# A change to a kernel

A Trainium2 kernel in raw Bass for eight cores. Each change is traced through the code before it is run; then its result is given, and at the end why.

## The inputs

From the reference program:

~~~python
D_MODEL = 1024
BATCH = 8
SEQ = 2048
DEPTH = 1
MLA_HEADS = D_MODEL // 128
QK_NOPE_DIM = 64
QK_ROPE_DIM = 32
V_HEAD_DIM = 64
Q_LORA_RANK = 3 * D_MODEL // 8
KV_LORA_RANK = D_MODEL // 4
MLA_WIDTH = MLA_HEADS * V_HEAD_DIM
CONV_CHANNELS = D_MODEL - MLA_WIDTH
CONV_WIDTH = 31
ROPE_THETA = 10000.0
Q_BLOCK = 128
N_EXPERTS = 16
CAPACITY_FACTOR = 2
D_FF_EXPERT = 2 * D_MODEL
IN_COLS = Q_LORA_RANK + KV_LORA_RANK + QK_ROPE_DIM + 2 * CONV_CHANNELS
DEEPNORM_ALPHA = (2.0 * DEPTH) ** 0.25
DEEPNORM_BETA = (8.0 * DEPTH) ** -0.25
LN_EPS = 1e-5
RMS_EPS = 1e-6
def setup_inputs(seed: int = 0) -> dict:
    key = jax.random.key(seed)
    ks = jax.random.split(key, 24)
    f32 = jnp.float32
    L = DEPTH
    def nrm(k, shape, scale):
        return jax.random.normal(k, shape, f32) * scale
    def gain(k, shape):
        return 1.0 + 0.02 * jax.random.normal(k, shape, f32)
    x = jax.random.normal(ks[0], (BATCH, SEQ, D_MODEL), f32)
    offsets = jax.random.randint(ks[1], (BATCH, 1), 0, 64, dtype=jnp.int32)
    positions = jnp.arange(SEQ, dtype=jnp.int32)[None, :] + offsets
    return {
        "x": x,
        "positions": positions,
        "emb_ln_g": gain(ks[2], (D_MODEL,)),
        "emb_ln_b": nrm(ks[3], (D_MODEL,), 0.02),
        "w_in": nrm(ks[4], (L, D_MODEL, IN_COLS), D_MODEL ** -0.5),
        "q_norm_g": gain(ks[5], (L, Q_LORA_RANK)),
        "w_qb": nrm(ks[6], (L, Q_LORA_RANK, MLA_HEADS * (QK_NOPE_DIM + QK_ROPE_DIM)), Q_LORA_RANK ** -0.5),
        "kv_norm_g": gain(ks[7], (L, KV_LORA_RANK)),
        "w_kvb": nrm(ks[8], (L, KV_LORA_RANK, MLA_HEADS * (QK_NOPE_DIM + V_HEAD_DIM)), KV_LORA_RANK ** -0.5),
        "conv_w": nrm(ks[9], (L, CONV_WIDTH, CONV_CHANNELS), CONV_WIDTH ** -0.5),
        "conv_b": nrm(ks[10], (L, CONV_CHANNELS), 0.02),
        "conv_ln_g": gain(ks[11], (L, CONV_CHANNELS)),
        "conv_ln_b": nrm(ks[12], (L, CONV_CHANNELS), 0.02),
        "w_o": nrm(ks[13], (L, MLA_WIDTH + CONV_CHANNELS, D_MODEL), D_MODEL ** -0.5 * DEEPNORM_BETA),
        "ln1_g": gain(ks[14], (L, D_MODEL)),
        "ln1_b": nrm(ks[15], (L, D_MODEL), 0.02),
        "w_router": nrm(ks[16], (L, D_MODEL, N_EXPERTS), D_MODEL ** -0.5),
        "w_gate": nrm(ks[17], (L, N_EXPERTS, D_MODEL, D_FF_EXPERT), D_MODEL ** -0.5),
        "w_up": nrm(ks[18], (L, N_EXPERTS, D_MODEL, D_FF_EXPERT), D_MODEL ** -0.5),
        "w_down": nrm(ks[19], (L, N_EXPERTS, D_FF_EXPERT, D_MODEL), D_FF_EXPERT ** -0.5 * DEEPNORM_BETA),
        "ln2_g": gain(ks[20], (L, D_MODEL)),
        "ln2_b": nrm(ks[21], (L, D_MODEL), 0.02),
    }
~~~

## The kernel

This version passes the check below. Parts that the changes do not touch are left out, as marked.

~~~python
import contextlib
import numpy as np
import ml_dtypes
import concourse.bass as bass
import concourse.mybir as mybir
from concourse.bass_utils import run_bass_kernel_spmd
F32 = mybir.dt.float32
BF16 = mybir.dt.bfloat16
I32 = mybir.dt.int32
AF = mybir.ActivationFunctionType
ALU = mybir.AluOpType
AX = mybir.AxisListType
S = 2048
D = 1024
NT = 16
H = 8
E = 16
# ... lines 18 to 20 left out
LN_EPS = 1e-5
RMS_EPS = 1e-6
# ... lines 23 to 26 left out
FG = 512
NCH = FF // FG
FPC = FG // 128
NWB = 5
PRE = [c for c in range(E * NCH) if c % 16 in (2, 5, 8, 11, 14)]
class Arena:
    LO = 16512
    HI = 229344
    def __init__(self, nc):
        self.nc = nc
        self.free = [(self.LO, self.HI)]
# ... lines 38 to 52 stand in the diff
                return t
        raise RuntimeError("SBUF arena out of memory for %s (%d bytes) free=%s" % (name, nbytes, self.free))
    def release(self, *tiles):
        for t in tiles:
            self.pending.append(self.live.pop(id(t)))
    def flush(self):
        segs = sorted(self.free + self.pending)
        self.pending = []
        out = []
        for lo, hi in segs:
            if lo == hi:
                continue
            if out and out[-1][1] == lo:
                out[-1] = (out[-1][0], hi)
            else:
                out.append((lo, hi))
        self.free = out
def build():
    nc = bass.Bass("TRN2", target_bir_lowering=False)
    ar = Arena(nc)
    st = contextlib.ExitStack()
    def sem(name):
        return st.enter_context(nc.semaphore(name))
    def din(name, shape, dtype=F32):
# ... lines 77 to 82 stand in the diff
    qg_d = din("q_norm_g", [128, 3])
    wqb_d = din("w_qb", [384, 768])
    kvg_d = din("kv_norm_g", [128, 2])
    wkvb_d = din("w_kvb", [256, 1024])
    cw_d = din("conv_w", [128, 4 * 31])
    cb_d = din("conv_b", [128, 4])
    clg_d = din("conv_ln_g", [128, 4])
    clb_d = din("conv_ln_b", [128, 4])
    wo_d = din("w_o", [D, D])
    g1_d = din("ln1_g", [128, D])
    b1_d = din("ln1_b", [128, D])
    wr_d = din("w_router", [D, E])
    g1pk_d = din("ln1_g_pk", [128, 8])
    b1pk_d = din("ln1_b_pk", [128, 8])
    wgu_d = din("w_gu", [E * NCH, 128, 16 * FG])
    wd_d = din("w_down", [E * NCH, 128, FPC * D])
    g2_d = din("ln2_g", [128, D])
    b2_d = din("ln2_b", [128, D])
    c_identf_d = din("c_identf", [128, 128])
    c_identb_d = din("c_identb", [128, 128], BF16)
    c_iota_d = din("c_iota", [128, 256])
    c_ustr_d = din("c_ustr", [128, 128], BF16)
# ... lines 105 to 109 left out
    wgu_s = nc.dram_tensor("w_gu_bf16", [len(PRE), 128, 16 * FG], BF16).ap()
    wd_s = nc.dram_tensor("w_down_bf16", [len(PRE), 128, FPC * D], BF16).ap()
    pst = [nc.alloc_psum_tensor("ps%d" % i, [128, 1024], F32) for i in range(4)]
    def bank(i):
        return pst[i // 2][:, (i % 2) * 512:(i % 2 + 1) * 512]
    def bankb(i):
        return pst[i // 2].bitcast(BF16)[:, (i % 2) * 1024:(i % 2 + 1) * 1024]
    def gate(e, ends):
        for s_, v_ in ends:
            e.wait_ge(s_, v_)
    def ln_tiles(nm, nrot):
        return [dict(st=ar.alloc(nm + "st", [128, 2, 6], F32), mv=ar.alloc(nm + "mv", [128, 2], F32), sd=ar.alloc(nm + "sd", [128, 1], F32),
                     rs=ar.alloc(nm + "rs", [128, 1], F32), nm=ar.alloc(nm + "nm", [128, 1], F32)) for _ in range(nrot)]
    def ln_free(lst):
        for d_ in lst:
            ar.release(d_["st"], d_["mv"], d_["sd"], d_["rs"], d_["nm"])
    identf = ar.alloc("identf", [128, 128], F32)
    identb = ar.alloc("identb", [128, 128], BF16)
    onesf = ar.alloc("onesf", [128, 128], F32)
    onesb = ar.alloc("onesb", [128, 128], BF16)
    iota_c = ar.alloc("iota_c", [128, 256], F32)
    ustr = ar.alloc("ustr", [128, 128], BF16)
    epsln = ar.alloc("epsln", [128, 1], F32)
    epsrms = ar.alloc("epsrms", [128, 1], F32)
    wq_f = ar.alloc("wq_f", [128, 3, 768], F32)
    wkv_f = ar.alloc("wkv_f", [128, 2, 1024], F32)
    qg = ar.alloc("qg", [128, 3], F32)
    kvg = ar.alloc("kvg", [128, 2], F32)
    Wq2 = ar.alloc("Wq2", [128, 3, 8, 128], BF16)
    Wk2 = ar.alloc("Wk2", [128, 2, 8, 64], BF16)
# ... lines 140 to 145 stand in the diff
    rt1 = ar.alloc("rt1", [128, 512], F32)
# ... lines 147 to 232 stand in the diff
            sc = qg[:, k:k + 1]
            e.tensor_scalar(out=Wq2[:, k, :, 64:96], in0=src[:, :, 64:96], scalar1=sc, scalar2=None, op0=ALU.mult).then_inc(dve_wp, 1)
            e.tensor_scalar(out=Wq2[:, k, :, 0:64], in0=src[:, :, 0:64], scalar1=sc, scalar2=None, op0=ALU.mult).then_inc(dve_wp, 1)
            e.tensor_scalar(out=Wq2[:, k, :, 96:112], in0=src[:, :, 80:96], scalar1=sc, scalar2=-1.0, op0=ALU.mult, op1=ALU.mult).then_inc(dve_wp, 1)
            e.tensor_scalar(out=Wq2[:, k, :, 112:128], in0=src[:, :, 64:80], scalar1=sc, scalar2=None, op0=ALU.mult).then_inc(dve_wp, 1)
        for k in range(2):
            src = wkv_f[:, k, :].rearrange("p (h c) -> p h c", c=128)
            sc = kvg[:, k:k + 1]
            e.tensor_scalar(out=Wk2[:, k, :, :], in0=src[:, :, 0:64], scalar1=sc, scalar2=None, op0=ALU.mult).then_inc(dve_wp, 1)
            e.tensor_scalar(out=Wv[:, k, :, :], in0=src[:, :, 64:128], scalar1=sc, scalar2=None, op0=ALU.mult).then_inc(dve_wp, 1)
        e.wait_ge(ld_pos, 32)
        e.tensor_copy(out=ang[:], in_=pos_i[:]).then_inc(dve_rr, 1)
        e.wait_ge(dve_rr, 1)
        e.tensor_scalar(out=ang[:], in0=ang[:], scalar1=invf[:], scalar2=None, op0=ALU.mult).then_inc(dve_rr, 1)
        for i, shift in enumerate((0.0, PI / 2.0)):
            n = 2 + 10 * i
            e.wait_ge(dve_rr, n)
            e.tensor_scalar(out=rt0[:], in0=ang[:], scalar1=shift, scalar2=1.0 / TWO_PI, op0=ALU.add, op1=ALU.mult).then_inc(dve_rr, 1)
            e.wait_ge(dve_rr, n + 1)
            e.tensor_copy(out=rti[:], in_=rt0[:]).then_inc(dve_rr, 1)
            e.wait_ge(dve_rr, n + 2)
            e.tensor_copy(out=rt0[:], in_=rti[:]).then_inc(dve_rr, 1)
            if i > 0:
                e.wait_ge(act_sin, i)
            e.tensor_scalar(out=rt1[:], in0=ang[:], scalar1=shift, scalar2=None, op0=ALU.add).then_inc(dve_rr, 1)
            e.wait_ge(dve_rr, n + 4)
            e.scalar_tensor_tensor(out=rt1[:], in0=rt0[:], scalar=-TWO_PI, in1=rt1[:], op0=ALU.mult, op1=ALU.add).then_inc(dve_rr, 1)
            e.wait_ge(dve_rr, n + 5)
            e.tensor_scalar(out=rt0[:], in0=rt1[:], scalar1=PI, scalar2=None, op0=ALU.is_gt).then_inc(dve_rr, 1)
            e.wait_ge(dve_rr, n + 6)
            e.scalar_tensor_tensor(out=rt1[:], in0=rt0[:], scalar=-TWO_PI, in1=rt1[:], op0=ALU.mult, op1=ALU.add).then_inc(dve_rr, 1)
            e.wait_ge(dve_rr, n + 7)
            e.tensor_scalar(out=rt0[:], in0=rt1[:], scalar1=-PI, scalar2=None, op0=ALU.is_lt).then_inc(dve_rr, 1)
            e.wait_ge(dve_rr, n + 8)
# ... lines 267 to 444 stand in the diff
            e.wait_ge(pe_stat, 4 * b + 4)
            e.tensor_scalar(out=cmean[pb][:], in0=bank(s1), scalar1=1.0 / 512.0, scalar2=None, op0=ALU.mult).then_inc(dve_nb, 1)
            e.wait_ge(dve_nb, 3 * b + 1)
            e.tensor_tensor(out=cm2[pb][:], in0=cmean[pb][:], in1=cmean[pb][:], op=ALU.mult).then_inc(dve_nb, 1)
            e.wait_ge(dve_nb, 3 * b + 2)
            e.scalar_tensor_tensor(out=cm2[pb][:], in0=bank(s1 + 1), scalar=1.0 / 512.0, in1=cm2[pb][:], op0=ALU.mult, op1=ALU.subtract).then_inc(dve_nb, 1)
            for m in range(4):
                n = 4 * b + m
# ... lines 453 to 460 stand in the diff
    vaug = ar.alloc("vaug", [128, NT, 8, 65], BF16)
    cqb = ar.alloc("cqb", [128, 3, 512], BF16)
    ckvb = ar.alloc("ckvb", [128, 2, 512], BF16)
    cqn = [ar.alloc("cqn", [128, 3, 512], BF16) for _ in range(2)]
    ckvn = [ar.alloc("ckvn", [128, 2, 512], BF16) for _ in range(2)]
    sqq = [ar.alloc("sqq", [128, 512], F32) for _ in range(2)]
    rq = ar.alloc("rq", [128, 512], F32)
    rk = ar.alloc("rk", [128, 512], F32)
    t1 = ar.alloc("t1", [96, 512], F32)
# ... lines 470 to 501 left out
    def pe_s2(e):
        gate(e, end_s1)
        e.wait_ge(dve_wl, 2)
        for kind, b in phases:
            if kind == "P":
                for c in range(6):
# ... lines 508 to 525 left out
                    if c >= 1:
# ... lines 527 to 529 left out
                        if j < 3:
                            if j == 0 and b >= 1:
                                e.wait_ge(act_rq, b)
                            e.matmul(bank(2), lhsT=onesf[:], rhs=sqq[n % 2][:], start=(j == 0), stop=(j == 2)).then_inc(pe_ss, 1)
                        else:
                            if j == 3 and b >= 1:
                                e.wait_ge(act_rk, b)
                            e.matmul(bank(3), lhsT=onesf[:], rhs=sqq[n % 2][:], start=(j == 3), stop=(j == 4)).then_inc(pe_ss, 1)
# ... lines 538 to 732 left out
    g0 = ar.alloc("g0", [128, D], F32)
    b0 = ar.alloc("b0", [128, D], F32)
# ... lines 735 to 743 left out
    NRX = 7
# ... lines 745 to 788 left out
    def sp_s5(e):
# ... lines 790 to 795 left out
        for t in range(NRX):
            e.dma_start(out=xt5[t][:], in_=x_d[t * 128:(t + 1) * 128, :]).then_inc(ld_xb[t], 16)
        for t in range(NT):
            if t + NRX < NT:
                e.wait_ge(dve_z, 2 * t + 2)
                e.dma_start(out=xt5[t % NRX][:], in_=x_d[(t + NRX) * 128:(t + NRX + 1) * 128, :]).then_inc(ld_xb[t % NRX], 16)
            e.wait_ge(pool_r, 2 * t + 2)
            e.dma_start(out=macc[t * 128:(t + 1) * 128, :], in_=r1[t % 2][:]).then_inc(st_macc[t % 2], 16)
    def pool_s5(e):
        gate(e, end_s4)
        e.wait_ge(dve_p5, 7)
        for it in range(2, NT + 6):
            t = it - 2
            if 0 <= t < NT:
                xt = xt5[t % NRX]
                e.wait_ge(act_bxn, t + 1)
                e.tensor_tensor(out=xt[:], in0=xt[:], in1=g0[:], op=ALU.mult).then_inc(pool_xg, 1)
            t = it - 6
            if 0 <= t < NT:
                r_ = r1[t % 2]
                e.wait_ge(act_zn, t + 1)
                if t >= 2:
                    e.wait_ge(st_macc[t % 2], 16 * (t // 2))
                e.tensor_tensor(out=r_[:], in0=zt[t % NRZ][:], in1=g1[:], op=ALU.mult).then_inc(pool_r, 1)
                e.wait_ge(pool_r, 2 * t + 1)
                e.tensor_tensor(out=r_[:], in0=r_[:], in1=b1[:], op=ALU.add).then_inc(pool_r, 1)
# ... lines 822 to 827 stand in the diff
        e.wait_ge(ld_wo, 16)
        e.wait_ge(dve_p5, 16)
        for it in range(2, NT + 7):
            t = it - 2
            if 0 <= t < NT:
                if t >= 2:
                    e.wait_ge(dve_z, 2 * (t - 1))
                for half in range(2):
                    pw = bank(2 * (t % 2) + half)
                    hs = slice(half * 512, (half + 1) * 512)
                    for k in range(8):
                        src = attnT[:, k, t * 128:(t + 1) * 128] if k < 4 else convT[:, k - 4, t * 128:(t + 1) * 128]
                        e.matmul(pw, lhsT=src, rhs=wo[:, k, hs], start=(k == 0), stop=False)
                    e.matmul(pw, lhsT=onesb[0:1, :], rhs=bh[0:1, hs], start=False, stop=False)
                    e.matmul(pw, lhsT=onesb[0:1, :], rhs=bl[0:1, hs], start=False, stop=True).then_inc(pe_wo, 1)
# ... lines 843 to 851 left out
            if 0 <= t < NT:
# ... lines 853 to 858 left out
                e.matmul(lgb[p], lhsT=onesf[0:1, :], rhs=brow[:], start=False, stop=True).then_inc(pe_lg, 1)
    def act_s5(e):
        gate(e, end_s4)
        for it in range(NT + 8):
            t = it
            if t < NT:
                T = lnB[t % NRL]
                e.wait_ge(dve_bag, t + 1)
                e.activation(out=T["sd"][:], in_=T["mv"][:, 1:2], func=AF.Ln, bias=epsln[:], scale=1.0).then_inc(act_bln, 1)
                e.wait_ge(act_bln, t + 1)
                e.activation(out=T["rs"][:], in_=T["sd"][:], func=AF.Exp, scale=-0.5).then_inc(act_brs, 1)
            t = it - 4
            if 0 <= t < NT:
                T = lnC[t % NRL]
                e.wait_ge(dve_cag, t + 1)
                e.activation(out=T["sd"][:], in_=T["mv"][:, 1:2], func=AF.Ln, bias=epsln[:], scale=1.0).then_inc(act_cl, 1)
                e.wait_ge(act_cl, t + 1)
                e.activation(out=T["rs"][:], in_=T["sd"][:], func=AF.Exp, scale=-0.5).then_inc(act_crs5, 1)
            t = it - 1
            if 0 <= t < NT:
                xt = xt5[t % NRX]
                T = lnB[t % NRL]
                e.wait_ge(dve_bnm, t + 1)
                e.activation(out=xt[:], in_=xt[:], func=AF.Identity, bias=T["nm"][:], scale=T["rs"][:]).then_inc(act_bxn, 1)
            t = it - 5
            if 0 <= t < NT:
# ... lines 885 to 887 left out
                e.activation(out=z[:], in_=z[:], func=AF.Identity, bias=T["nm"][:], scale=T["rs"][:]).then_inc(act_zn, 1)
            t = it - 6
            if 0 <= t < NT:
                e.wait_ge(act_zn, t + 1)
                e.activation(out=h1b[:, t, :], in_=zt[t % NRZ][:], func=AF.Copy).then_inc(act_h1b, 1)
# ... lines 893 to 895 left out
                e.activation(out=h1T[t % 2][:], in_=pst[2][:], func=AF.Copy).then_inc(act_h1T, 1)
            t = it - 7
            if 0 <= t < NT:
# ... lines 899 to 902 left out
                e.activation(out=sex[p][:], in_=lgb[p], func=AF.Exp, bias=nmx[p][:], scale=1.0).then_inc(act_se, 1)
    def dve_s5(e):
        gate(e, end_s4)
        e.wait_ge(ld_s5, 112)
        e.tensor_scalar(out=g0[:], in0=g0[:], scalar1=ALPHA, scalar2=None, op0=ALU.mult).then_inc(dve_p5, 1)
        e.tensor_scalar(out=b0[:], in0=b0[:], scalar1=ALPHA, scalar2=None, op0=ALU.mult).then_inc(dve_p5, 1)
        e.wait_ge(dve_p5, 2)
        e.tensor_copy(out=bh[:], in_=b0[0:1, :]).then_inc(dve_p5, 1)
        e.wait_ge(dve_p5, 3)
        e.tensor_tensor(out=blf[:], in0=b0[0:1, :], in1=bh[:], op=ALU.subtract).then_inc(dve_p5, 1)
# ... lines 913 to 920 left out
        for it in range(NT + 8):
# ... lines 922 to 931 left out
            if 0 <= t < NT:
                z = zt[t % NRZ]
                xt = xt5[t % NRX]
# ... lines 935 to 956 left out
                e.scalar_tensor_tensor(out=T["nm"][:], in0=T["mv"][:, 0:1], scalar=-1.0, in1=T["rs"][:], op0=ALU.mult, op1=ALU.mult).then_inc(dve_bnm, 1)
# ... lines 958 to 961 left out
                e.scalar_tensor_tensor(out=T["nm"][:], in0=T["mv"][:, 0:1], scalar=-1.0, in1=T["rs"][:], op0=ALU.mult, op1=ALU.mult).then_inc(dve_cnm, 1)
# ... lines 963 to 1105 left out
    act_sa = sem("act_silu")
# ... lines 1107 to 1261 left out
    dve_ot = sem("dve_out")
    act_dln = sem("act_dln")
    act_drs = sem("act_drstd")
    act_dxn = sem("act_dxn")
    pool_dg = sem("pool_dgain")
# ... lines 1267 to 1289 left out
        for it in range(NT + 1):
# ... lines 1291 to 1303 left out
    def dve_s8(e):
        gate(e, end_s7)
        e.wait_ge(ld_g2, 32)
        for it in range(NT + 2):
            t = it
            if t < NT:
# ... lines 1310 to 1315 left out
                e.bn_aggr(out=T["mv"][:], in_=T["st"][:]).then_inc(dve_dag, 1)
            t = it - 1
            if 0 <= t < NT:
                T = lnD[t % NR7]
                e.wait_ge(act_drs, t + 1)
                e.scalar_tensor_tensor(out=T["nm"][:], in0=T["mv"][:, 0:1], scalar=-1.0, in1=T["rs"][:], op0=ALU.mult, op1=ALU.mult).then_inc(dve_dnm, 1)
            t = it - 2
            if 0 <= t < NT:
                p = t % NR7
                e.wait_ge(pool_dg, t + 1)
                if t >= NR7:
                    e.wait_ge(st_out[p], 16 * (t // NR7))
                e.tensor_tensor(out=ot[p][:], in0=rt[p][:], in1=b2[:], op=ALU.add).then_inc(dve_ot, 1)
# ... lines 1329 to 1378 left out
def _consts():
# ... lines 1380 to 1382 left out
    ustr = np.triu(np.ones((128, 128), dtype=np.float32), k=1)
    half = 16
    invf = (np.float32(10000.0) ** (-np.arange(half, dtype=np.float32) / np.float32(half))).astype(np.float32)
    invf = np.concatenate([invf] * 8).reshape(128, 1)
# ... lines 1387 to 1393 left out
def _bc(v):
    return np.ascontiguousarray(np.broadcast_to(np.asarray(v, dtype=np.float32).reshape(1, -1), (128, v.size)))
def _pk(v, k):
    return np.ascontiguousarray(np.asarray(v, dtype=np.float32).reshape(k, 128).T)
def _pack_gu(wg, wu):
    out = np.empty((E, NCH, 128, 2, 8, FG), np.float32)
    out[:, :, :, 0] = wg.reshape(E, 8, 128, NCH, FG).transpose(0, 3, 2, 1, 4)
    out[:, :, :, 1] = wu.reshape(E, 8, 128, NCH, FG).transpose(0, 3, 2, 1, 4)
    return out.reshape(E * NCH, 128, 16 * FG)
def _pack_down(wd):
    return np.ascontiguousarray(wd.reshape(E, NCH, FPC, 128, D).transpose(0, 1, 3, 2, 4)).reshape(E * NCH, 128, FPC * D)
_CACHE = {}
# ... lines 1406 to 1411 stand in the diff
        "conv_w": np.ascontiguousarray(f(inputs["conv_w"])[0].reshape(31, 4, 128).transpose(2, 1, 0).reshape(128, 4 * 31)),
        "conv_b": _pk(f(inputs["conv_b"])[0], 4), "conv_ln_g": _pk(f(inputs["conv_ln_g"])[0], 4), "conv_ln_b": _pk(f(inputs["conv_ln_b"])[0], 4),
        "w_o": f(inputs["w_o"])[0], "ln1_g": _bc(f(inputs["ln1_g"])[0]), "ln1_b": _bc(f(inputs["ln1_b"])[0]),
        "ln1_g_pk": _pk(f(inputs["ln1_g"])[0], 8), "ln1_b_pk": _pk(f(inputs["ln1_b"])[0], 8),
        "w_router": f(inputs["w_router"])[0], "w_gu": _pack_gu(f(inputs["w_gate"])[0], f(inputs["w_up"])[0]), "w_down": _pack_down(f(inputs["w_down"])[0]),
        "ln2_g": _bc(f(inputs["ln2_g"])[0]), "ln2_b": _bc(f(inputs["ln2_b"])[0]),
    }
    shared.update(_consts())
    x = f(inputs["x"])
    pos = f(inputs["positions"]).astype(np.int32)
# ... lines 1422 to 1437 left out
~~~

## The check

Each version is built for the chip and then run in the instruction-level simulator with its race detector on. The run must end, and the outputs must be finite and agree with the reference within bounds. A version can fail by a data race, a semaphore race, a deadlock, NaN or inf, wrong values, a read of memory that it has not written, or a refusal by the build. The simulator fills memory that was never written with NaN and refuses most reads of bytes that still belong to an earlier tile.

## Change 1, to the kernel above

~~~diff
--- before.py
+++ after.py
@@ -38,15 +38,20 @@
         self.pending = []
         self.n = 0
         self.live = {}
-    def alloc(self, name, shape, dtype):
+    def alloc(self, name, shape, dtype, top=False):
         esz = 2 if dtype == BF16 else 4
         nbytes = esz
         for d_ in shape[1:]:
             nbytes *= d_
         nbytes = (nbytes + 63) // 64 * 64
-        for i, (lo, hi) in enumerate(self.free):
+        order = list(enumerate(self.free))
+        for i, (lo, hi) in order[::-1] if top else order:
             if hi - lo >= nbytes:
-                self.free[i] = (lo + nbytes, hi)
+                if top:
+                    self.free[i] = (lo, hi - nbytes)
+                    lo = hi - nbytes
+                else:
+                    self.free[i] = (lo + nbytes, hi)
                 self.n += 1
                 t = self.nc.alloc_sbuf_tensor_at("%s_%d" % (name, self.n), list(shape), dtype, offset=lo)
                 self.live[id(t)] = (lo, lo + nbytes)
@@ -77,6 +82,8 @@
         return nc.dram_tensor(name, list(shape), dtype, kind="ExternalInput").ap()
     x_d = din("x", [S, D])
     pos_d = din("pos", [128, 512], I32)
+    g0pk_d = din("emb_ln_g_pk", [128, 8])
+    b0pk_d = din("emb_ln_b_pk", [128, 8])
     g0_d = din("emb_ln_g", [128, D])
     b0_d = din("emb_ln_b", [128, D])
     w_in_d = din("w_in", [D, 1696])
@@ -140,6 +147,198 @@
     Wv = ar.alloc("Wv", [128, 2, 8, 64], BF16)
     cosT = ar.alloc("cosT", [96, S], F32)
     sinT = ar.alloc("sinT", [96, S], F32)
+    cw = ar.alloc("cw", [128, 4 * 31], F32)
+    Dg = ar.alloc("Dg", [128, 4 * 31, 128], BF16)
+    hcp = ar.alloc("hcp", [128, 4, S + 30], BF16)
+    hT = ar.alloc("hT", [128, 8, S], BF16)
+    sig = [ar.alloc("sig", [128, 512], F32) for _ in range(2)]
+    g0pk = ar.alloc("g0pk", [128, 8], F32)
+    b0pk = ar.alloc("b0pk", [128, 8], F32)
+    NR1 = 7
+    NHB = 6
+    xta = [ar.alloc("xt", [128, D], F32) for _ in range(NR1)]
+    hb = [ar.alloc("hb", [128, D], BF16) for _ in range(NHB)]
+    stA = [ar.alloc("stA", [128, 2, 6], F32) for _ in range(2)]
+    mvA = ar.alloc("mvA", [128, NT, 2], F32)
+    sdA = ar.alloc("sdA", [128, NT], F32)
+    rsA = ar.alloc("rsA", [128, NT], F32)
+    nmA = ar.alloc("nmA", [128, NT], F32)
+    wc = ar.alloc("wc", [128, 8, 1024], BF16)
+    wl = ar.alloc("wl", [128, 8, 704], BF16, top=True)
+    ld_wc = sem("ld_wc")
+    ld_wl = sem("ld_wl")
+    precast = sem("precast")
+    def cast_chunks(e, lo, hi):
+        for i in range(lo, hi):
+            e.dma_start(out=wgu_s[i], in_=wgu_d[PRE[i]]).then_inc(precast, 16)
+            e.dma_start(out=wd_s[i], in_=wd_d[PRE[i]]).then_inc(precast, 16)
+    ld_id = sem("ld_identb")
+    ld_const = sem("ld_const")
+    ld_w = sem("ld_w")
+    ld_pos = sem("ld_pos")
+    ld_cw = sem("ld_cw")
+    ld_g0 = sem("ld_g0")
+    ld_row = [sem("ld_row%d" % i) for i in range(NR1)]
+    def row_loads(passes, p):
+        return 16 * sum(len(range(p, NT, ring)) for ring in passes if p < ring)
+    ld_xa = ld_row
+    st_rope = sem("st_rope")
+    pool_c = sem("pool_const")
+    pool_edge = sem("pool_edge")
+    pool_diag = sem("pool_diag")
+    dve_wp = sem("dve_wprep")
+    dve_rr = sem("dve_angle")
+    dve_st = sem("dve_stats")
+    dve_ag = sem("dve_aggr")
+    dve_nm = sem("dve_nmr")
+    dve_hb = sem("dve_hb")
+    act_sin = sem("act_sin")
+    act_ln = sem("act_lnvar")
+    act_rs = sem("act_rstd")
+    act_hT = sem("act_hT")
+    act_sig = sem("act_sig")
+    dve_hcp = sem("dve_hcp")
+    pe_tr = sem("pe_hbT")
+    pe_glu = sem("pe_glu")
+    def sp_s0(e):
+        e.dma_start(out=xta[0][:], in_=x_d[0:128, :]).then_inc(ld_xa[0], 16)
+        e.dma_start(out=identb[:], in_=c_identb_d).then_inc(ld_id, 16)
+        for t in range(1, 4):
+            e.dma_start(out=xta[t][:], in_=x_d[t * 128:(t + 1) * 128, :]).then_inc(ld_xa[t], 16)
+        e.dma_start(out=g0pk[:], in_=g0pk_d).then_inc(ld_g0, 16)
+        e.dma_start(out=b0pk[:], in_=b0pk_d).then_inc(ld_g0, 16)
+        e.dma_start(out=cw[:], in_=cw_d).then_inc(ld_cw, 16)
+        for t in range(4, NR1):
+            e.dma_start(out=xta[t][:], in_=x_d[t * 128:(t + 1) * 128, :]).then_inc(ld_xa[t], 16)
+        for t in range(NR1, NT):
+            p = t % NR1
+            e.wait_ge(dve_hb, t - NR1 + 1)
+            e.dma_start(out=xta[p][:], in_=x_d[t * 128:(t + 1) * 128, :]).then_inc(ld_xa[p], 16)
+        e.dma_start(out=wq_f[:], in_=wqb_d.rearrange("(k p) f -> p k f", p=128)).then_inc(ld_w, 16)
+        e.dma_start(out=wkv_f[:], in_=wkvb_d.rearrange("(k p) f -> p k f", p=128)).then_inc(ld_w, 16)
+        e.dma_start(out=qg[:], in_=qg_d).then_inc(ld_w, 16)
+        e.dma_start(out=kvg[:], in_=kvg_d).then_inc(ld_w, 16)
+        e.dma_start(out=identf[:], in_=c_identf_d).then_inc(ld_const, 16)
+        e.dma_start(out=iota_c[:], in_=c_iota_d).then_inc(ld_const, 16)
+        e.dma_start(out=ustr[:], in_=c_ustr_d).then_inc(ld_const, 16)
+    def pool_s0(e):
+        e.dma_start(out=wc[:], in_=w_in_d.rearrange("(k p) f -> p k f", p=128)[:, :, 672:1696]).then_inc(ld_wc, 16)
+        e.memset(epsln[:], LN_EPS).then_inc(pool_c, 1)
+        e.memset(epsrms[:], RMS_EPS).then_inc(pool_c, 1)
+        e.memset(onesf[:], 1.0).then_inc(pool_c, 1)
+        e.memset(onesb[:], 1.0).then_inc(pool_c, 1)
+        e.memset(hcp[:, :, 0:15], 0.0).then_inc(pool_edge, 1)
+        e.memset(hcp[:, :, S + 15:S + 30], 0.0).then_inc(pool_edge, 1)
+        e.dma_start(out=wl[:, :, 0:672], in_=w_in_d.rearrange("(k p) f -> p k f", p=128)[:, :, 0:672]).then_inc(ld_wl, 16)
+        e.wait_ge(ld_id, 16)
+        e.wait_ge(ld_cw, 16)
+        for m in range(4):
+            e.tensor_tensor(out=Dg[:, m * 31:(m + 1) * 31, :], in0=identb[:].unsqueeze(1).to_broadcast([128, 31, 128]),
+                            in1=cw[:, m * 31:(m + 1) * 31].unsqueeze(2).to_broadcast([128, 31, 128]), op=ALU.mult).then_inc(pool_diag, 1)
+        e.wait_ge(dve_st, NT - 2)
+        cast_chunks(e, 0, 5)
+    def dve_s0(e):
+        def stats(t):
+            p = t % NR1
+            e.wait_ge(ld_xa[p], 16 * (t // NR1 + 1))
+            if t >= 2:
+                e.wait_ge(dve_ag, t - 1)
+            e.bn_stats(out=stA[t % 2][:, 0, :], in_=xta[p][:, 0:512])
+            e.bn_stats(out=stA[t % 2][:, 1, :], in_=xta[p][:, 512:1024]).then_inc(dve_st, 1)
+            e.wait_ge(dve_st, t + 1)
+            e.bn_aggr(out=mvA[:, t, :], in_=stA[t % 2][:]).then_inc(dve_ag, 1)
+        def apply(b):
+            e.wait_ge(act_rs, b + 1)
+            e.scalar_tensor_tensor(out=nmA[:, 4 * b:4 * b + 4], in0=mvA[:, 4 * b:4 * b + 4, 0], scalar=-1.0, in1=rsA[:, 4 * b:4 * b + 4], op0=ALU.mult, op1=ALU.mult).then_inc(dve_nm, 1)
+            e.wait_ge(dve_nm, b + 1)
+            for t in range(4 * b, 4 * b + 4):
+                if t >= NHB:
+                    e.wait_ge(pe_tr, t - NHB + 1)
+                e.tensor_scalar(out=hb[t % NHB][:], in0=xta[t % NR1][:], scalar1=rsA[:, t:t + 1], scalar2=nmA[:, t:t + 1], op0=ALU.mult, op1=ALU.add).then_inc(dve_hb, 1)
+        def glu(it):
+            b, m = divmod(it, 4)
+            e.wait_ge(act_sig, it + 1)
+            e.tensor_tensor(out=hcp[:, m, 15 + b * 512:15 + (b + 1) * 512], in0=bank((it % 2) * 2), in1=sig[it % 2][:], op=ALU.mult).then_inc(dve_hcp, 1)
+        for t in range(5):
+            stats(t)
+        apply(0)
+        for t in range(5, 9):
+            stats(t)
+        apply(1)
+        for b in range(4):
+            glu(4 * b)
+            glu(4 * b + 1)
+            if b < 2:
+                for t in range(4 * b + 9, min(4 * b + 13, NT)):
+                    stats(t)
+            glu(4 * b + 2)
+            glu(4 * b + 3)
+            if b < 2:
+                apply(b + 2)
+    def act_s0(e):
+        def rstd(b):
+            e.wait_ge(dve_ag, 4 * b + 4)
+            e.activation(out=sdA[:, 4 * b:4 * b + 4], in_=mvA[:, 4 * b:4 * b + 4, 1], func=AF.Ln, bias=epsln[:], scale=1.0).then_inc(act_ln, 1)
+            e.wait_ge(act_ln, b + 1)
+            e.activation(out=rsA[:, 4 * b:4 * b + 4], in_=sdA[:, 4 * b:4 * b + 4], func=AF.Exp, scale=-0.5).then_inc(act_rs, 1)
+        def evac(b):
+            e.wait_ge(pe_tr, 4 * b + 4)
+            for k in range(8):
+                e.activation(out=hT[:, k, b * 512:(b + 1) * 512], in_=bankb(4 + k // 2)[:, (k % 2) * 512:(k % 2 + 1) * 512], func=AF.Identity, bias=b0pk[:, k:k + 1], scale=g0pk[:, k:k + 1]).then_inc(act_hT, 1)
+        def sigm(it):
+            e.wait_ge(pe_glu, it + 1)
+            if it >= 2:
+                e.wait_ge(dve_hcp, it - 1)
+            e.activation(out=sig[it % 2][:], in_=bank((it % 2) * 2 + 1), func=AF.Sigmoid).then_inc(act_sig, 1)
+        e.wait_ge(pool_c, 1)
+        rstd(0)
+        e.wait_ge(ld_g0, 32)
+        evac(0)
+        rstd(1)
+        for b in range(4):
+            sigm(4 * b)
+            sigm(4 * b + 1)
+            if b < 3:
+                evac(b + 1)
+            sigm(4 * b + 2)
+            sigm(4 * b + 3)
+            if b < 2:
+                rstd(b + 2)
+    def pe_s0(e):
+        def turn(b):
+            for j in range(4):
+                t = 4 * b + j
+                e.wait_ge(dve_hb, t + 1)
+                if j == 0 and b >= 1:
+                    e.wait_ge(act_hT, 8 * b)
+                for k in range(8):
+                    i_ = e.transpose(out=bankb(4 + k // 2)[:, (k % 2) * 512 + j * 128:(k % 2) * 512 + (j + 1) * 128], in_=hb[t % NHB][:, k * 128:(k + 1) * 128], identity=identb[:])
+                i_.then_inc(pe_tr, 1)
+        def glu(it):
+            b, m = divmod(it, 4)
+            pa = (it % 2) * 2
+            if m == 0:
+                e.wait_ge(act_hT, 8 * b + 8)
+            if it >= 2:
+                e.wait_ge(dve_hcp, it - 1)
+            for k in range(8):
+                e.matmul(bank(pa), lhsT=wc[:, k, m * 128:(m + 1) * 128], rhs=hT[:, k, b * 512:(b + 1) * 512], start=(k == 0), stop=(k == 7))
+            for k in range(8):
+                i_ = e.matmul(bank(pa + 1), lhsT=wc[:, k, 512 + m * 128:512 + (m + 1) * 128], rhs=hT[:, k, b * 512:(b + 1) * 512], start=(k == 0), stop=(k == 7))
+            i_.then_inc(pe_glu, 1)
+        e.wait_ge(ld_id, 16)
+        turn(0)
+        e.wait_ge(ld_wc, 16)
+        for b in range(4):
+            glu(4 * b)
+            glu(4 * b + 1)
+            if b < 3:
+                turn(b + 1)
+            glu(4 * b + 2)
+            glu(4 * b + 3)
+    end_s0 = [(dve_hcp, 16), (act_hT, 32), (dve_hb, NT), (pe_tr, NT), (pe_glu, 16), (act_sig, 16)]
+    ar.release(wc, *xta, *hb, *stA, mvA, sdA, rsA, nmA, g0pk, b0pk, *sig)
+    ar.flush()
     pos_i = ar.alloc("pos_i", [128, 512], I32)
     ang = ar.alloc("ang", [128, 512], F32)
     rt0 = ar.alloc("rt0", [128, 512], F32)
@@ -147,86 +346,95 @@
     rti = ar.alloc("rti", [128, 512], I32)
     rsc = [ar.alloc("rsc", [128, 512], F32) for _ in range(2)]
     invf = ar.alloc("invf", [128, 1], F32)
-    cw = ar.alloc("cw", [128, 4 * 31], F32)
-    Dg = ar.alloc("Dg", [128, 4 * 31, 128], BF16)
-    hT = ar.alloc("hT", [128, 8, S], BF16)
-    g0a = ar.alloc("g0", [128, D], F32)
-    b0a = ar.alloc("b0", [128, D], F32)
-    NR1 = 6
-    xta = [ar.alloc("xt", [128, D], F32) for _ in range(NR1)]
-    hb = [ar.alloc("hb", [128, D], BF16) for _ in range(NR1)]
-    lnA = ln_tiles("lnA", NR1)
-    wc = ar.alloc("wc", [128, 8, 1024], BF16)
-    wl = ar.alloc("wl", [128, 8, 704], BF16)
-    ld_wc = sem("ld_wc")
-    ld_wl = sem("ld_wl")
-    precast = sem("precast")
-    def cast_chunks(e, lo, hi):
-        for i in range(lo, hi):
-            e.dma_start(out=wgu_s[i], in_=wgu_d[PRE[i]]).then_inc(precast, 16)
-            e.dma_start(out=wd_s[i], in_=wd_d[PRE[i]]).then_inc(precast, 16)
-    ld_const = sem("ld_const")
-    ld_w = sem("ld_w")
-    ld_pos = sem("ld_pos")
-    ld_cw = sem("ld_cw")
-    ld_g0 = sem("ld_g0")
-    ld_row = [sem("ld_row%d" % i) for i in range(NR1 + 1)]
-    def row_loads(passes, p):
-        return 16 * sum(len(range(p, NT, ring)) for ring in passes if p < ring)
-    ld_xa = ld_row
-    st_rope = sem("st_rope")
-    pool_c = sem("pool_const")
-    dve_wp = sem("dve_wprep")
-    dve_rr = sem("dve_angle")
-    dve_dg = sem("dve_Dg")
-    dve_st = sem("dve_stats")
-    dve_ag = sem("dve_aggr")
-    dve_nm = sem("dve_nmr")
-    dve_hb = sem("dve_hb")
-    act_sin = sem("act_sin")
-    act_ln = sem("act_lnvar")
-    act_rs = sem("act_rstd")
-    act_xn = sem("act_xn")
-    act_hT = sem("act_hT")
-    pool_g = sem("pool_gain")
-    pe_tr = sem("pe_hbT")
-    def sp_s0(e):
-        e.dma_start(out=identf[:], in_=c_identf_d).then_inc(ld_const, 16)
-        e.dma_start(out=identb[:], in_=c_identb_d).then_inc(ld_const, 16)
-        e.dma_start(out=iota_c[:], in_=c_iota_d).then_inc(ld_const, 16)
-        e.dma_start(out=ustr[:], in_=c_ustr_d).then_inc(ld_const, 16)
-        e.dma_start(out=wq_f[:], in_=wqb_d.rearrange("(k p) f -> p k f", p=128)).then_inc(ld_w, 16)
-        e.dma_start(out=wkv_f[:], in_=wkvb_d.rearrange("(k p) f -> p k f", p=128)).then_inc(ld_w, 16)
-        e.dma_start(out=qg[:], in_=qg_d).then_inc(ld_w, 16)
-        e.dma_start(out=kvg[:], in_=kvg_d).then_inc(ld_w, 16)
+    convT = ar.alloc("convT", [128, 4, S], BF16, top=True)
+    cb = ar.alloc("cb", [128, 4], F32)
+    clg = ar.alloc("clg", [128, 4], F32)
+    clb = ar.alloc("clb", [128, 4], F32)
+    yc = [ar.alloc("yc", [128, 4, 512], F32) for _ in range(2)]
+    ysq = [ar.alloc("ysq", [128, 512], F32) for _ in range(2)]
+    cmean = [ar.alloc("cmean", [128, 512], F32) for _ in range(2)]
+    cm2 = [ar.alloc("cm2", [128, 512], F32) for _ in range(2)]
+    crstd = [ar.alloc("crstd", [128, 512], F32) for _ in range(2)]
+    ctmp = [ar.alloc("ctmp", [128, 512], F32) for _ in range(2)]
+    ld_conv = sem("ld_conv")
+    pe_conv = sem("pe_conv")
+    act_ysq = sem("act_ysq")
+    pe_stat = sem("pe_stat")
+    dve_nb = sem("dve_cvar")
+    act_cln = sem("act_cln")
+    act_crs = sem("act_crstd")
+    dve_sub = sem("dve_csub")
+    pool_cm = sem("pool_cmul")
+    act_silu = sem("act_convT")
+    def sp_s1(e):
+        gate(e, end_s0)
+        e.dma_start(out=cb[:], in_=cb_d).then_inc(ld_conv, 16)
+        e.dma_start(out=clg[:], in_=clg_d).then_inc(ld_conv, 16)
+        e.dma_start(out=clb[:], in_=clb_d).then_inc(ld_conv, 16)
         e.dma_start(out=pos_i[:], in_=pos_d).then_inc(ld_pos, 16)
         e.dma_start(out=invf[:], in_=c_invf_d).then_inc(ld_pos, 16)
-        e.dma_start(out=cw[:], in_=cw_d).then_inc(ld_cw, 16)
-        e.dma_start(out=g0a[:], in_=g0_d).then_inc(ld_g0, 16)
-        e.dma_start(out=b0a[:], in_=b0_d).then_inc(ld_g0, 16)
-        for t in range(NR1):
-            e.dma_start(out=xta[t][:], in_=x_d[t * 128:(t + 1) * 128, :]).then_inc(ld_xa[t], 16)
         for i, dst in enumerate((sinT, cosT)):
             e.wait_ge(act_sin, i + 1)
             for blk in range(4):
                 e.dma_start(out=dst[64:96, blk * 512:(blk + 1) * 512], in_=rsc[i][blk * 32:(blk + 1) * 32, :]).then_inc(st_rope, 16)
-        for t in range(NR1, NT):
-            p = t % NR1
-            e.wait_ge(dve_hb, t - NR1 + 1)
-            e.dma_start(out=xta[p][:], in_=x_d[t * 128:(t + 1) * 128, :]).then_inc(ld_xa[p], 16)
-    def pool_s0(e):
-        e.dma_start(out=wc[:], in_=w_in_d.rearrange("(k p) f -> p k f", p=128)[:, :, 672:1696]).then_inc(ld_wc, 16)
-        e.dma_start(out=wl[:, :, 0:672], in_=w_in_d.rearrange("(k p) f -> p k f", p=128)[:, :, 0:672]).then_inc(ld_wl, 16)
-        e.memset(onesf[:], 1.0).then_inc(pool_c, 1)
-        e.memset(onesb[:], 1.0).then_inc(pool_c, 1)
-        e.memset(epsln[:], LN_EPS).then_inc(pool_c, 1)
-        e.memset(epsrms[:], RMS_EPS).then_inc(pool_c, 1)
-        e.wait_ge(ld_g0, 32)
-        for t in range(NT):
-            xt = xta[t % NR1]
-            e.wait_ge(act_xn, t + 1)
-            e.tensor_tensor(out=xt[:], in0=xt[:], in1=g0a[:], op=ALU.mult).then_inc(pool_g, 1)
-    def dve_s0(e):
+    def pool_s1(e):
+        gate(e, end_s0)
+        for n in range(16):
+            b, m = divmod(n, 4)
+            e.wait_ge(dve_sub, n + 1)
+            e.wait_ge(act_crs, b + 1)
+            e.tensor_tensor(out=ctmp[m % 2][:], in0=ctmp[m % 2][:], in1=crstd[b % 2][:], op=ALU.mult).then_inc(pool_cm, 1)
+    def pe_s1(e):
+        gate(e, end_s0)
+        e.wait_ge(pool_edge, 2)
+        e.wait_ge(pool_c, 4)
+        for i in range(17):
+            if i < 16:
+                b, m = divmod(i, 4)
+                if i < 4:
+                    e.wait_ge(pool_diag, i + 1)
+                if i >= 2:
+                    e.wait_ge(act_ysq, i - 1)
+                for k in range(31):
+                    i_ = e.matmul(bank(i % 2), lhsT=Dg[:, m * 31 + k, :], rhs=hcp[:, m, b * 512 + k:b * 512 + k + 512], start=(k == 0), stop=(k == 30))
+                i_.then_inc(pe_conv, 1)
+            if i >= 1:
+                j = i - 1
+                b, m = divmod(j, 4)
+                e.wait_ge(act_ysq, j + 1)
+                if m == 0 and b >= 2:
+                    e.wait_ge(dve_nb, 3 * (b - 1))
+                s1 = 4 + (b % 2) * 2
+                e.matmul(bank(s1), lhsT=onesf[:], rhs=yc[b % 2][:, m, :], start=(m == 0), stop=(m == 3))
+                e.matmul(bank(s1 + 1), lhsT=onesf[:], rhs=ysq[j % 2][:], start=(m == 0), stop=(m == 3)).then_inc(pe_stat, 1)
+    def act_s1(e):
+        gate(e, end_s0)
+        e.wait_ge(ld_conv, 48)
+        for i in range(19):
+            if i < 16:
+                b, m = divmod(i, 4)
+                e.wait_ge(pe_conv, i + 1)
+                if i >= 8:
+                    e.wait_ge(dve_sub, i - 7)
+                e.activation(out=yc[b % 2][:, m, :], in_=bank(i % 2), func=AF.Identity, bias=cb[:, m:m + 1], scale=1.0)
+                if i >= 2:
+                    e.wait_ge(pe_stat, i - 1)
+                e.activation(out=ysq[i % 2][:], in_=bank(i % 2), func=AF.Square, bias=cb[:, m:m + 1], scale=1.0).then_inc(act_ysq, 1)
+            if i in (3, 4):
+                e.wait_ge(dve_rr, 12 + 10 * (i - 3))
+                e.activation(out=rsc[i - 3][:], in_=rt1[:], func=AF.Sin).then_inc(act_sin, 1)
+            if i >= 6 and (i - 6) % 4 == 0:
+                b = (i - 6) // 4
+                e.wait_ge(dve_nb, 3 * b + 3)
+                e.activation(out=crstd[b % 2][:], in_=cm2[b % 2][:], func=AF.Ln, bias=epsln[:], scale=1.0).then_inc(act_cln, 1)
+                e.wait_ge(act_cln, b + 1)
+                e.activation(out=crstd[b % 2][:], in_=crstd[b % 2][:], func=AF.Exp, scale=-0.5).then_inc(act_crs, 1)
+                for m in range(4):
+                    n = 4 * b + m
+                    e.wait_ge(pool_cm, n + 1)
+                    e.activation(out=convT[:, m, b * 512:(b + 1) * 512], in_=ctmp[m % 2][:], func=AF.Silu, bias=clb[:, m:m + 1], scale=clg[:, m:m + 1]).then_inc(act_silu, 1)
+    def dve_s1(e):
+        gate(e, end_s0)
         e.wait_ge(ld_w, 64)
         for k in range(3):
             src = wq_f[:, k, :].rearrange("p (h c) -> p h c", c=96)
@@ -267,178 +475,6 @@
             e.scalar_tensor_tensor(out=rt1[:], in0=rt0[:], scalar=TWO_PI, in1=rt1[:], op0=ALU.mult, op1=ALU.add).then_inc(dve_rr, 1)
             e.wait_ge(dve_rr, n + 9)
             e.tensor_scalar(out=rt1[:], in0=rt1[:], scalar1=-3.1415925, scalar2=3.1415925, op0=ALU.max, op1=ALU.min).then_inc(dve_rr, 1)
-        e.wait_ge(ld_const, 64)
-        e.wait_ge(ld_cw, 16)
-        for m in range(4):
-            e.tensor_tensor(out=Dg[:, m * 31:(m + 1) * 31, :], in0=identb[:].unsqueeze(1).to_broadcast([128, 31, 128]),
-                            in1=cw[:, m * 31:(m + 1) * 31].unsqueeze(2).to_broadcast([128, 31, 128]), op=ALU.mult).then_inc(dve_dg, 1)
-        e.wait_ge(ld_g0, 32)
-        for it in range(NT + 2):
-            t = it
-            if t < NT:
-                p = t % NR1
-                T = lnA[p]
-                e.wait_ge(ld_xa[p], 16 * (t // NR1 + 1))
-                e.bn_stats(out=T["st"][:, 0, :], in_=xta[p][:, 0:512])
-                e.bn_stats(out=T["st"][:, 1, :], in_=xta[p][:, 512:1024]).then_inc(dve_st, 1)
-                e.wait_ge(dve_st, t + 1)
-                e.bn_aggr(out=T["mv"][:], in_=T["st"][:]).then_inc(dve_ag, 1)
-            t = it - 1
-            if 0 <= t < NT:
-                T = lnA[t % NR1]
-                e.wait_ge(act_rs, t + 1)
-                e.scalar_tensor_tensor(out=T["nm"][:], in0=T["mv"][:, 0:1], scalar=-1.0, in1=T["rs"][:], op0=ALU.mult, op1=ALU.mult).then_inc(dve_nm, 1)
-            t = it - 2
-            if 0 <= t < NT:
-                p = t % NR1
-                e.wait_ge(pool_g, t + 1)
-                if t >= NR1:
-                    e.wait_ge(pe_tr, t - NR1 + 1)
-                e.tensor_tensor(out=hb[p][:], in0=xta[p][:], in1=b0a[:], op=ALU.add).then_inc(dve_hb, 1)
-    def act_s0(e):
-        e.wait_ge(pool_c, 4)
-        for i in range(2):
-            e.wait_ge(dve_rr, 12 + 10 * i)
-            e.activation(out=rsc[i][:], in_=rt1[:], func=AF.Sin).then_inc(act_sin, 1)
-        for it in range(NT + 3):
-            t = it
-            if t < NT:
-                T = lnA[t % NR1]
-                e.wait_ge(dve_ag, t + 1)
-                e.activation(out=T["sd"][:], in_=T["mv"][:, 1:2], func=AF.Ln, bias=epsln[:], scale=1.0).then_inc(act_ln, 1)
-                e.wait_ge(act_ln, t + 1)
-                e.activation(out=T["rs"][:], in_=T["sd"][:], func=AF.Exp, scale=-0.5).then_inc(act_rs, 1)
-            t = it - 1
-            if 0 <= t < NT:
-                p = t % NR1
-                T = lnA[p]
-                e.wait_ge(dve_nm, t + 1)
-                e.activation(out=xta[p][:], in_=xta[p][:], func=AF.Identity, bias=T["nm"][:], scale=T["rs"][:]).then_inc(act_xn, 1)
-            t = it - 3
-            if 0 <= t < NT:
-                e.wait_ge(pe_tr, t + 1)
-                e.activation(out=hT[:, :, t * 128:(t + 1) * 128], in_=bankb(t % 2).rearrange("p (k c) -> p k c", c=128), func=AF.Copy).then_inc(act_hT, 1)
-    def pe_s0(e):
-        e.wait_ge(ld_const, 64)
-        for t in range(NT):
-            e.wait_ge(dve_hb, t + 1)
-            if t >= 2:
-                e.wait_ge(act_hT, t - 1)
-            for k in range(8):
-                i_ = e.transpose(out=bankb(t % 2)[:, k * 128:(k + 1) * 128], in_=hb[t % NR1][:, k * 128:(k + 1) * 128], identity=identb[:])
-            i_.then_inc(pe_tr, 1)
-    end_s0 = [(act_hT, NT), (dve_hb, NT), (pe_tr, NT), (pool_g, NT), (st_rope, 128)]
-    ar.release(wq_f, wkv_f, qg, kvg, pos_i, ang, rt0, rt1, rti, invf, *rsc, *xta, *hb, g0a, b0a)
-    ln_free(lnA)
-    ar.flush()
-    convT = ar.alloc("convT", [128, 4, S], BF16)
-    hcp = ar.alloc("hcp", [128, 4, S + 30], BF16)
-    cb = ar.alloc("cb", [128, 4], F32)
-    clg = ar.alloc("clg", [128, 4], F32)
-    clb = ar.alloc("clb", [128, 4], F32)
-    sig = [ar.alloc("sig", [128, 512], F32) for _ in range(2)]
-    yc = [ar.alloc("yc", [128, 4, 512], F32) for _ in range(2)]
-    ysq = [ar.alloc("ysq", [128, 512], F32) for _ in range(2)]
-    cmean = [ar.alloc("cmean", [128, 512], F32) for _ in range(2)]
-    cm2 = [ar.alloc("cm2", [128, 512], F32) for _ in range(2)]
-    crstd = [ar.alloc("crstd", [128, 512], F32) for _ in range(2)]
-    ctmp = [ar.alloc("ctmp", [128, 512], F32) for _ in range(2)]
-    ld_conv = sem("ld_conv")
-    pool_edge = sem("pool_edge")
-    pe_glu = sem("pe_glu")
-    act_sig = sem("act_sig")
-    dve_hcp = sem("dve_hcp")
-    pe_conv = sem("pe_conv")
-    act_ysq = sem("act_ysq")
-    pe_stat = sem("pe_stat")
-    dve_nb = sem("dve_cvar")
-    act_cln = sem("act_cln")
-    act_crs = sem("act_crstd")
-    dve_sub = sem("dve_csub")
-    pool_cm = sem("pool_cmul")
-    act_silu = sem("act_convT")
-    def sp_s1(e):
-        gate(e, end_s0)
-        e.dma_start(out=cb[:], in_=cb_d).then_inc(ld_conv, 16)
-        e.dma_start(out=clg[:], in_=clg_d).then_inc(ld_conv, 16)
-        e.dma_start(out=clb[:], in_=clb_d).then_inc(ld_conv, 16)
-    def pool_s1(e):
-        gate(e, end_s0)
-        cast_chunks(e, 0, 5)
-        e.memset(hcp[:, :, 0:15], 0.0).then_inc(pool_edge, 1)
-        e.memset(hcp[:, :, S + 15:S + 30], 0.0).then_inc(pool_edge, 1)
-        for n in range(16):
-            b, m = divmod(n, 4)
-            e.wait_ge(dve_sub, n + 1)
-            e.wait_ge(act_crs, b + 1)
-            e.tensor_tensor(out=ctmp[m % 2][:], in0=ctmp[m % 2][:], in1=crstd[b % 2][:], op=ALU.mult).then_inc(pool_cm, 1)
-    def pe_s1(e):
-        gate(e, end_s0)
-        e.wait_ge(ld_wc, 16)
-        for it in range(16):
-            b, m = divmod(it, 4)
-            pa = (it % 2) * 2
-            if it >= 2:
-                e.wait_ge(dve_hcp, it - 1)
-            for k in range(8):
-                e.matmul(bank(pa), lhsT=wc[:, k, m * 128:(m + 1) * 128], rhs=hT[:, k, b * 512:(b + 1) * 512], start=(k == 0), stop=(k == 7))
-            for k in range(8):
-                i_ = e.matmul(bank(pa + 1), lhsT=wc[:, k, 512 + m * 128:512 + (m + 1) * 128], rhs=hT[:, k, b * 512:(b + 1) * 512], start=(k == 0), stop=(k == 7))
-            i_.then_inc(pe_glu, 1)
-        e.wait_ge(pool_edge, 2)
-        e.wait_ge(dve_dg, 4)
-        for i in range(17):
-            if i < 16:
-                b, m = divmod(i, 4)
-                e.wait_ge(dve_hcp, 15 if i == 0 else min(16, (b + 1) * 4 + m + 1))
-                if i >= 2:
-                    e.wait_ge(act_ysq, i - 1)
-                for k in range(31):
-                    i_ = e.matmul(bank(i % 2), lhsT=Dg[:, m * 31 + k, :], rhs=hcp[:, m, b * 512 + k:b * 512 + k + 512], start=(k == 0), stop=(k == 30))
-                i_.then_inc(pe_conv, 1)
-            if i >= 1:
-                j = i - 1
-                b, m = divmod(j, 4)
-                e.wait_ge(act_ysq, j + 1)
-                if m == 0 and b >= 2:
-                    e.wait_ge(dve_nb, 3 * (b - 1))
-                s1 = 4 + (b % 2) * 2
-                e.matmul(bank(s1), lhsT=onesf[:], rhs=yc[b % 2][:, m, :], start=(m == 0), stop=(m == 3))
-                e.matmul(bank(s1 + 1), lhsT=onesf[:], rhs=ysq[j % 2][:], start=(m == 0), stop=(m == 3)).then_inc(pe_stat, 1)
-    def act_s1(e):
-        gate(e, end_s0)
-        for it in range(16):
-            e.wait_ge(pe_glu, it + 1)
-            if it >= 2:
-                e.wait_ge(dve_hcp, it - 1)
-            e.activation(out=sig[it % 2][:], in_=bank((it % 2) * 2 + 1), func=AF.Sigmoid).then_inc(act_sig, 1)
-        e.wait_ge(ld_conv, 48)
-        for i in range(19):
-            if i < 16:
-                b, m = divmod(i, 4)
-                e.wait_ge(pe_conv, i + 1)
-                if i >= 8:
-                    e.wait_ge(dve_sub, i - 7)
-                e.activation(out=yc[b % 2][:, m, :], in_=bank(i % 2), func=AF.Identity, bias=cb[:, m:m + 1], scale=1.0)
-                if i >= 2:
-                    e.wait_ge(pe_stat, i - 1)
-                e.activation(out=ysq[i % 2][:], in_=bank(i % 2), func=AF.Square, bias=cb[:, m:m + 1], scale=1.0).then_inc(act_ysq, 1)
-            if i >= 6 and (i - 6) % 4 == 0:
-                b = (i - 6) // 4
-                e.wait_ge(dve_nb, 3 * b + 3)
-                e.activation(out=crstd[b % 2][:], in_=cm2[b % 2][:], func=AF.Ln, bias=epsln[:], scale=1.0).then_inc(act_cln, 1)
-                e.wait_ge(act_cln, b + 1)
-                e.activation(out=crstd[b % 2][:], in_=crstd[b % 2][:], func=AF.Exp, scale=-0.5).then_inc(act_crs, 1)
-                for m in range(4):
-                    n = 4 * b + m
-                    e.wait_ge(pool_cm, n + 1)
-                    e.activation(out=convT[:, m, b * 512:(b + 1) * 512], in_=ctmp[m % 2][:], func=AF.Silu, bias=clb[:, m:m + 1], scale=clg[:, m:m + 1]).then_inc(act_silu, 1)
-    def dve_s1(e):
-        gate(e, end_s0)
-        for it in range(16):
-            b, m = divmod(it, 4)
-            e.wait_ge(act_sig, it + 1)
-            e.tensor_tensor(out=hcp[:, m, 15 + b * 512:15 + (b + 1) * 512], in0=bank((it % 2) * 2), in1=sig[it % 2][:], op=ALU.mult).then_inc(dve_hcp, 1)
         for b in range(4):
             s1 = 4 + (b % 2) * 2
             pb = b % 2
@@ -453,8 +489,8 @@
                 if n >= 2:
                     e.wait_ge(act_silu, n - 1)
                 e.tensor_tensor(out=ctmp[m % 2][:], in0=yc[pb][:, m, :], in1=cmean[pb][:], op=ALU.subtract).then_inc(dve_sub, 1)
-    end_s1 = [(act_silu, 16), (pe_stat, 16), (dve_sub, 16), (pool_cm, 16)]
-    ar.release(wc, hcp, cw, cb, clg, clb, Dg, *sig, *yc, *ysq, *cmean, *cm2, *crstd, *ctmp)
+    end_s1 = [(act_silu, 16), (pe_stat, 16), (dve_sub, 16), (pool_cm, 16), (st_rope, 128), (dve_wp, 16)]
+    ar.release(wq_f, wkv_f, qg, kvg, pos_i, ang, rt0, rt1, rti, invf, *rsc, hcp, cw, cb, clg, clb, Dg, *yc, *ysq, *cmean, *cm2, *crstd, *ctmp)
     ar.flush()
     qT = ar.alloc("qT", [128, 8, S], BF16)
     kT = ar.alloc("kT", [128, 8, S], BF16)
@@ -822,6 +858,7 @@
     def pe_s5(e):
         gate(e, end_s4)
         e.wait_ge(ld_s5, 112)
+        e.wait_ge(ld_const, 48)
         for k in range(8):
             i_ = e.matmul(bank(7)[0:1, 0:E], lhsT=b1pk[:, k:k + 1], rhs=wr[:, k, :], start=(k == 0), stop=(k == 7))
         i_.then_inc(pe_brow, 1)
@@ -1406,6 +1443,7 @@
 def make_in_maps(inputs, cores):
     f = lambda a: np.ascontiguousarray(np.asarray(a))
     shared = {
+        "emb_ln_g_pk": _pk(f(inputs["emb_ln_g"]), 8), "emb_ln_b_pk": _pk(f(inputs["emb_ln_b"]), 8),
         "emb_ln_g": _bc(f(inputs["emb_ln_g"])), "emb_ln_b": _bc(f(inputs["emb_ln_b"])),
         "w_in": f(inputs["w_in"])[0], "q_norm_g": _pk(f(inputs["q_norm_g"])[0], 3), "w_qb": f(inputs["w_qb"])[0],
         "kv_norm_g": _pk(f(inputs["kv_norm_g"])[0], 2), "w_kvb": f(inputs["w_kvb"])[0],
~~~

### Trace

1. The diff in order:
- `Arena.alloc` gains `top=`.
- Packed inputs `g0pk_d` and `b0pk_d` are added.
- Stage 0 is rewritten. `cw`, `Dg`, `hcp`, `hT`, `sig` are allocated early; the row ring has `NR1 = 7`, the `hb` ring `NHB = 6`. Statistics go in groups of four, gain and bias are applied in `evac`, and GLU moves in (banks 0-3, transposes in banks 4-7). Pool builds `Dg` (`pool_diag`).
- Weight preparation, rope and conv become stage 1.
- `end_s0`, `end_s1` and the releases change.
- `pe_s5` waits `ld_const` 48.
- The host adds the two packed vectors.

2. Arena. With `top`, the list is reversed but `i` keeps its original index, `self.free[i] = (lo, hi - nbytes)`, and `lo` is reset before `self.live` is recorded. A later release returns the right range.

3. Does stage 0 fit? The arena has 212832 bytes. Constants are 2944, `wq_f` to `kvg` 17536, `Wq2`/`Wk2`/`Wv` 10240, `cosT` and `sinT` 16384: 47104. `cw` 512, `Dg` 31744, `hcp` 16640, `hT` 32768 give 128768. `sig` 4096, gains 128, `xta` 28672, `hb` 12288, `stA` 128, `mvA` 128, three 64s, `wc` 16384 and `wl` 11264 reach 202048. It fits.

4. Does stage 1 fit? The flush leaves one segment from 128768 to 201568, 72800 bytes. Five angle tiles 10240, `rsc` 4096, `invf` 64, `convT` 16384, `cb`/`clg`/`clb` 192, `yc` 16384, and five pairs of 4096 (20480) total 67840. That leaves 4960 bytes. In stage 2 the free pieces are 17536, 48896 and 56416. `qT` takes the second, `kT` the third, `vaug` (16640) the first; the remaining printed tiles (25600) fit in 16128 + 23648. Allocations in lines 470-501 and later are left out, so later totals cannot be formed.

5. Can the stage 0 row ring deadlock? DVE runs stats 0-4 and `apply(0)`, giving `dve_hb` 4. Rows 7 and 8 need `dve_hb` 1 and 2, so stats 5-8 proceed. `apply(1)` needs `act_rs` 2, which needs `dve_ag` 8, reached; ACT reaches `rstd(1)` after `evac(0)`, which needs `pe_tr` 4 from `turn(0)`. Row 6 writes `hb[0]` after `pe_tr` 1. Middle trip, b=1: stats 13-15 need row 15 loaded, hence `dve_hb` 9, and `apply(2)` has already given 12. Last: `apply(3)`, t=15, needs `pe_tr` 10; `turn(2)` gives 12 and needs only `dve_hb` 12 and `act_hT` 16. No cycle here.

6. Can GLU, transpose and evacuation block one another? PE order is `turn(0)`, glu 0, 1, `turn(1)`, glu 2, 3. glu 0 needs `act_hT` 8; ACT does `evac(0)` before `sigm(0)`. `turn(1)` needs `dve_hb` 8, already issued before DVE's glu(0). ACT does `sigm` 0, 1, then `evac(1)` on `pe_tr` 8, then `sigm(2)`. glu 2 needs `dve_hcp` 1. glu 4 needs `act_hT` 16 from `evac(1)`. For b=3, glu 12 needs 32; `evac(3)` comes between sigm 9 and 10. The chain advances throughout.

7. Are the PSUM banks ordered? `turn(b)` rewrites banks 4-7 only after `act_hT` 8b, all eight reads of the previous group; `evac` starts after `pe_tr` 4b+4, when all four rows are transposed. The PSUM page of the Trainium skill says two engines must not meet in one bank and quadrant; glu banks 0-3 are reused on `dve_hcp` it-1, and that DVE multiply itself followed `act_sig`, so both readers are done. DVE reads `bank(pa)` while ACT reads `bank(pa + 1)`, separate banks. Stage 1 conv and statistics banks start after the gate includes `dve_hcp` 16 and `act_hT` 32.

8. Operands and values. `evac` reads bf16 PSUM at aligned offsets and writes bf16 SBUF, with [128,1] scale and bias after `ld_g0` 32. The ScalarE page of the Trainium skill gives `func(scale * in + bias)`, so it makes normalised times gain plus bias. `_pk` places feature k*128+p at [p,k], matching transpose k. `hT[:, k, b*512...]` receives j*128 row blocks in token order.

9. Same-engine reads. `bn_aggr` waits `dve_st` t+1, and `stA` reuse waits `dve_ag` t-1. `nmA` follows `act_rs`, which itself follows `dve_ag`; `hb` writes follow `dve_nm`. `xta` is overwritten only after its `dve_hb`. All are ordered.

10. `Dg` moves to Pool. Both inputs and output are SBUF; `ld_id` 16 and `ld_cw` 16 precede it, and PE waits `pool_diag` i+1 for its first four uses. `hcp` edges have `pool_edge` 2, interiors the gate's `dve_hcp` 16. `cast_chunks` waits `dve_st` 14, which needs nothing from Pool beyond `epsln`, already issued.

11. ACT waits `pool_c` 1 only: is `epsrms` later unordered? `epsln` is now the first memset, so 1 covers it. PE waits `pool_c` 4 before conv, and ACT waits `pe_conv`, so `epsrms` and `onesf` are ordered transitively.

12. Rope in stage 1. `dve_rr` reaches 12 after the first pass and 22 after the second. ACT takes Sin at i=3 on 12 and i=4 on 22; DVE's second write of `rt1` waits `act_sin` 1. By i=3 ACT needs only `pe_conv` 4, and PE needs no DVE value before b=2. SP then posts 2*4*16 = 128, equal to `st_rope` 128.

13. Releases. `wc`, `xta`, `hb`, `sig` and the statistics are finished under `end_s0`; all stage 1 engines gate on it, including SP before `pos_i`. `end_s1` adds `dve_wp` 16 = 3*4+2*2, covering `wq_f`, `qg` and PE's later weights. `Dg` and `hcp` readers end before `act_silu` 16.

14. Removed `ld_const` 64. Three loads now give 48, waited in `pe_s5`; `identb` has `ld_id`. Uses of `identf`, `iota_c` and `ustr` lie in left-out lines; none is printed before that wait. `ld_row` still has seven entries, and `row_loads` takes ring sizes; its call is left out.

15. Forecast: no printed fault remains. The riskiest access is the reuse of transpose banks 4-7 against `evac`; `e.wait_ge(act_hT, 8 * b)` closes it. The residual risk is later space and left-out uses of the constants. The version should pass.

Verdict before the run: it passes the check (chance of passing: 86 in 100).

### Result

The version passed the check. It also gave the right result on a Trainium2 chip.

## Why change 1 passed

A near version failed with a data race:

~~~text
RaceCondition: Single-core race (core 0)
READ(rt_239_281) without proper synchronization with prior op WRITE(rt_239_281) which is Activation instruction #1099, but this READ is only synchronized with Activation instructions through #1098.
Prior Instruction I-3948 : ACT Activation out=[dt.float32@rt_239_281_set:[[1024, 128], [1, 1024]]] in=[dt.float32@rt_239_281_set:[[1024, 128], [1, 1024]], dt.float32@lnDnm_255_297_set:[[1, 128], [1, 1]], dt.float32@lnDrs_254_296_set:[[1, 128], [1, 1]], 0] func=ActivationFunctionType.Identity  update:S[act_dxn]++1
[cut]
~~~

From that version to this one:

~~~diff
--- before.py
+++ after.py
@@ -186,5 +186,5 @@
     pool_c = sem("pool_const")
     pool_edge = sem("pool_edge")
-    pool_dg = sem("pool_Dg")
+    pool_diag = sem("pool_diag")
     dve_wp = sem("dve_wprep")
     dve_rr = sem("dve_angle")
@@ -235,5 +235,5 @@
         for m in range(4):
             e.tensor_tensor(out=Dg[:, m * 31:(m + 1) * 31, :], in0=identb[:].unsqueeze(1).to_broadcast([128, 31, 128]),
-                            in1=cw[:, m * 31:(m + 1) * 31].unsqueeze(2).to_broadcast([128, 31, 128]), op=ALU.mult).then_inc(pool_dg, 1)
+                            in1=cw[:, m * 31:(m + 1) * 31].unsqueeze(2).to_broadcast([128, 31, 128]), op=ALU.mult).then_inc(pool_diag, 1)
         e.wait_ge(dve_st, NT - 2)
         cast_chunks(e, 0, 5)
@@ -393,5 +393,5 @@
                 b, m = divmod(i, 4)
                 if i < 4:
-                    e.wait_ge(pool_dg, i + 1)
+                    e.wait_ge(pool_diag, i + 1)
                 if i >= 2:
                     e.wait_ge(act_ysq, i - 1)
~~~

The near version broke on a Python name. `build()` defines the stage functions as closures, and the printed stage 8 code binds `pool_dg = sem("pool_dgain")`, on which `dve_s8` does `e.wait_ge(pool_dg, t + 1)` before adding `b2` to `rt[p]`. The calls are left out, but the stage functions must run after that assignment, since otherwise the rename shown above could change nothing; so in the near version `pool_dg` inside `pool_s0` and `pe_s1` means that last semaphore.

The near version used `pool_dg` for the `Dg` builds too, and differs only in that name. Its four builds therefore put 4 on the stage 8 semaphore. PE's waits still hold, but the stage 8 waits for t = 0 to 3 are met from the start, and later ones four Pool results early. The message fits: a READ of `rt_239_281` not ordered behind the ACT Identity write that updates `act_dxn`. The reader is cut off; it is likely the DVE add.

Here `pool_diag = sem("pool_diag")`, the `.then_inc(pool_diag, 1)` and the `e.wait_ge(pool_diag, i + 1)` use a name bound nowhere else in the printed code, so `pool_dg` counts gain work only. The rule comes from Python scoping in the code; the message supports it.

The trace in hindsight. The forecast was right, but no step asked whether a new semaphore name is bound again later; step 10 checked only the counts of `pool_diag`.

Step 10: "needs nothing from Pool beyond `epsln`" is false. `dve_st` 14 comes from `stats(13)`, after `glu(5)`; that chain needs `ld_wc` 16, a DMA Pool issues. It is Pool's first instruction, so there is no cycle.

Step 12: "ACT needs only `pe_conv` 4" is false: at i=3 it also waits `pe_stat` 2 (and earlier `ld_conv` 48).

Steps 4, 11 and 14 rested partly on left-out lines: later space, the use of `epsrms`, the constants and the `row_loads` call. The pass settles these for the simulator, and the chip result was right.

To carry over. When a change adds a semaphore inside one large builder whose stage functions are closures, search the whole function for a later assignment of the same Python name, since a closure called afterwards uses the last binding.
